# A change to a kernel

A Trainium2 kernel in Tile. Each change is traced through the code before it is run; then its result is given, and at the end why.

## The inputs

From the reference program:

~~~python
D_MODEL = 1024
BATCH = 1
SEQ = 1024
DEPTH = 1
CHUNK = 64
D_MIX = D_MODEL
NORM_EPS = 1e-5
GLA_HEADS = 4
GLA_WIDTH = 3 * D_MIX // 8
GLA_DV = GLA_WIDTH // GLA_HEADS
GLA_DK = GLA_DV // 2
GLA_GATE_RANK = 16
GLA_GATE_TEMP = 16.0
RET_HEADS = 4
RET_WIDTH = 3 * D_MIX // 8
RET_DV = RET_WIDTH // RET_HEADS
RET_DK = RET_DV // 2
ROPE_BASE = 10000.0
S5_WIDTH = D_MIX - GLA_WIDTH - RET_WIDTH
S5_GROUP_DIM = 16
S5_GROUPS = S5_WIDTH // S5_GROUP_DIM
S5_STATE = 64
N_EXPERTS = 32
TOP_K = 4
D_FF = D_MODEL
SWIGLU_LIMIT = 7.0
SWIGLU_ALPHA = 1.702
EXPERT_BLOCK = 128
IN_SIZES = (GLA_HEADS * GLA_DK, GLA_HEADS * GLA_DK, GLA_WIDTH, GLA_WIDTH, GLA_GATE_RANK,
            RET_HEADS * RET_DK, RET_HEADS * RET_DK, RET_WIDTH, RET_WIDTH, S5_WIDTH)
IN_COLS = sum(IN_SIZES)
kernel_name = 'hybrid_gla_retnet_s5_moe_adaln'
_first_inputs = setup_inputs
_narrow_inputs = setup_inputs
~~~

The reference program's inputs, by name, type and shape:

~~~text
x: float32 [1, 1024, 1024]
c: float32 [1, 1024]
norm1_w: float32 [1, 1024]
norm2_w: float32 [1, 1024]
w_mod: float32 [1, 1024, 6144]
b_mod: float32 [1, 6144]
w_in: float32 [1, 1024, 2576]
gla_w_a2: float32 [1, 16, 192]
gla_b_a: float32 [1, 192]
gla_norm_w: float32 [1, 384]
ret_norm_w: float32 [1, 384]
s5_a_re: float32 [1, 16, 64]
s5_a_im: float32 [1, 16, 64]
s5_log_dt: float32 [1, 16]
s5_b_re: float32 [1, 16, 64, 16]
s5_b_im: float32 [1, 16, 64, 16]
s5_c_re: float32 [1, 16, 16, 64]
s5_c_im: float32 [1, 16, 16, 64]
s5_d: float32 [1, 256]
s5_w_glu: float32 [1, 256, 256]
s5_b_glu: float32 [1, 256]
w_out: float32 [1, 1024, 1024]
router_w: float32 [1, 1024, 32]
router_b: float32 [1, 32]
w_up: float32 [1, 32, 1024, 2048]
b_up: float32 [1, 32, 2048]
w_down: float32 [1, 32, 1024, 1024]
b_down: float32 [1, 32, 1024]
final_norm_w: float32 [1024]
~~~

## The kernel

This version passes the check below. Parts that the changes do not touch are left out, as marked.

~~~python
import math
from contextlib import ExitStack
import numpy as np
import concourse.bass as bass
import concourse.tile as tile
from concourse import mybir
from concourse.bass import ds
from concourse._compat import with_exitstack
F32 = mybir.dt.float32
F16 = mybir.dt.float16
I32 = mybir.dt.int32
U32 = mybir.dt.uint32
AF = mybir.ActivationFunctionType
OP = mybir.AluOpType
AX = mybir.AxisListType
D = 1024
T = 1024
NT = T // 128
EPS = 1e-5
SW = 256.0
SX = 4.0
UN = 1.0 / (SW * SX)
GH, DK, DV = 4, 48, 96
# ... lines 24 to 27 left out
NE = 32
TOPK = 4
STRIDE = 1152
SG, SP, SH, SL = 16, 64, 16, 8
SN = T // SL
CAPS = [210, 192, 182, 174, 168, 164, 160, 158, 154, 150, 148, 146, 142, 140, 138, 136,
# ... lines 34 to 36 left out
ORDER = [r for q in range(15) for r in (29 - q, q)] + [30, 31]
BANKS = {"j": 2, "g": 3, "s": 2, "o": 1}
CST = {}
def _constants():
    cols = {}
    parts = []
    at = 0
    def add(name, a):
        nonlocal at
# ... lines 46 to 49 left out
        cols[name] = (at, a.shape[1])
        at += a.shape[1]
        parts.append(a)
# ... lines 53 to 63 left out
    CST["first"] = at
# ... lines 65 to 76 left out
    add("thr", (np.array(CAPS)[:, None] + 128 * np.arange(8)[None, :]).reshape(1, -1))
# ... lines 78 to 84 left out
def _rope():
# ... lines 86 to 91 left out
    ks = np.tile(1.0 / dec, (NT, 1))[:, :, None] * DK ** -0.5
    both = []
    for f in (np.cos(ang), np.sin(ang)):
        both.append(np.concatenate([f[:, None, :] * qs, f[:, None, :] * ks], axis=1).reshape(T, 192))
# ... lines 96 to 102 left out
def build(ctx, tc, A, out, dbg=None):
    nc = tc.nc
    V, S, G, PE, SY = nc.vector, nc.scalar, nc.gpsimd, nc.tensor, nc.sync
    dbg = dbg or {}
    MULT, ADD, SUB, MIN, MAX = OP.mult, OP.add, OP.subtract, OP.min, OP.max
# ... lines 108 to 111 left out
    def pst(shape=(128, 512), dt=F32, tag="g"):
        return ps.tile(list(shape), dt, name=f"ps_{tag}", bufs=BANKS[tag])
# ... lines 114 to 116 left out
    SY.dma_start(C[:, 0:W0], A["consts"][:, 0:W0])
# ... lines 118 to 138 left out
    idtab = dram.tile([NE * STRIDE, 2], I32, name="idtab")
# ... lines 140 to 145 left out
    def split(hi, lo, src, scale):
        S.activation(hi, src, AF.Copy, scale=scale)
        V.scalar_tensor_tensor(lo, src, scale, hi, op0=MULT, op1=SUB)
# ... lines 149 to 164 left out
    w_mod, w_in, w_out, xs_in = A["w_mod"][0], A["w_in"][0], A["w_out"][0], A["x"][0]
# ... lines 166 to 171 left out
    def load_next(n=1):
        for _ in range(n):
            if blocks:
                src, k, cols, nk = blocks.pop(0)
                w = early.pop(0) if early and len(staged_w) >= 4 else wst.tile([128, 1152], F32, name="wst")
                width = sum(c1 - c0 for c0, c1 in cols)
                w3 = w[:, 0:nk * width].rearrange("p (k n) -> p k n", k=nk)
                at = 0
                for c0, c1 in cols:
                    SY.dma_start(w3[:, :, at:at + c1 - c0],
                                 src[k * 128:(k + nk) * 128, c0:c1].rearrange("(k p) n -> p k n", p=128))
                    at += c1 - c0
                staged_w.append(w)
    def want(src, *cols, nk=1):
        blocks.extend((src, k, cols, nk) for k in range(0, 8, nk))
# ... lines 187 to 189 left out
    want(w_in, (C_SU, C_SU + 256), (C_GA, C_GA + 16), nk=4)
    want(w_in, (0, GLA_COLS))
    for k in range(8):
        blocks.append((w_in, k, ((C_RQ, C_RQ + RET_COLS),), 1))
        blocks.append((w_mod, k, ((2048, 3072),), 1))
    want(w_mod, (3072, 4096))
    for k in OUT_ORDER:
        blocks.append((w_out, k, ((0, D),), 1))
    want(w_mod, (4096, 5120))
    want(w_mod, (5120, 6144))
    def small(name, shape=(128, SG)):
        return s5p.tile(list(shape), F32, name=name)
    def temp(name, shape=(128, SG)):
        return s5t.tile(list(shape), F32, name=name)
    NV = 72
    vrow = temp("vrow", [NV, 128])
    for r0, src in ((0, A["b_mod"]), (48, A["c"]), (56, A["norm1_w"]), (64, A["norm2_w"])):
        n = src.shape[1] // 128
        SY.dma_start(vrow[r0:r0 + n, :], src.rearrange("o (k p) -> (o k) p", p=128))
# ... lines 209 to 217 left out
    for q, nm in enumerate(("s5_a_re", "s5_a_im")):
        G.dma_start(nat[:, q], A[nm][0][:, None, :].to_broadcast([16, 2, SP]))
    dt = temp("dt")
    G.dma_start(dt, row_bcast(A["s5_log_dt"][0], SG))
# ... lines 222 to 236 left out
    G.dma_start(wa2[0:16, :], A["gla_w_a2"][0])
    G.dma_start(wa2[16:17, :], A["gla_b_a"])
    def load_rest():
        br, bi = (A[n][0].rearrange("g p h -> p g h") for n in ("s5_b_re", "s5_b_im"))
        for t, r, b in ((X1, 0, br), (X1, 64, bi), (X2, 0, bi), (X2, 64, br)):
            SY.dma_start(t[r:r + 64], b)
        for fl in range(2):
            for q in range(2):
                SY.dma_start(cn[:, :, fl, q, :], A[("s5_c_re", "s5_c_im")[q ^ fl]][0].rearrange(
                    "(m g) h p -> (g h) m p", m=2))
        SY.dma_start(b2, A["s5_b_glu"].rearrange("o (m p) -> (o m) p", p=128))
        SY.dma_start(drow.rearrange("p g h -> p (g h)"), row_bcast(A["s5_d"][0], 256, 16))
        yield
        SY.dma_start(C[:, W0:W], A["consts"][:, W0:W])
        yield
        SY.dma_start(wglu, A["s5_w_glu"][0].rearrange("(k p) n -> p k n", p=128))
        nb = STRIDE // 128
# ... lines 254 to 267 left out
    S.activation(cond, vec[:, 48:56], AF.Exp, scale=-1.0)
    V.tensor_scalar(cond, cond, 1.0, None, op0=ADD)
# ... lines 270 to 311 left out
    def mod_block(b):
        ac = pBc["pB"].tile([128, 1024], F32, name="ac")
        G.memset(ac, 0.0)
        SY.dma_start(ac[0:1, :], A["b_mod"][0:1, b * 1024:(b + 1) * 1024])
# ... lines 316 to 320 left out
    def mod_rows(ac):
        for q in range(2):
            p = pst(tag="og"[q])
            PE.matmul(p, ones, ac[:, q * 512:(q + 1) * 512], start=True, stop=True)
            yield slice(q * 512, (q + 1) * 512), p
# ... lines 326 to 333 left out
    def precise_exp(x, name, shape):
        k, q = temp(name + "k", shape), temp(name + "q", shape)
        V.tensor_scalar(x, x, -87.0, 88.0, op0=MAX, op1=MIN)
# ... lines 337 to 339 left out
        V.tensor_scalar(k, k, MAGIC, None, op0=SUB)
# ... lines 341 to 353 left out
        e = s5t.tile(list(shape), I32, name=name + "e")
        V.tensor_scalar(e, k, 127.0, float(2 ** 23), op0=ADD, op1=MULT)
        yield
        V.tensor_tensor(x, q, e.bitcast(F32), op=MULT)
# ... lines 358 to 367 left out
        V.tensor_tensor(dt, dt, dtm, op=MULT)
# ... lines 369 to 380 left out
        V.tensor_tensor(LM, LM, LMm, op=MULT)
# ... lines 382 to 384 left out
    def s5_turn():
# ... lines 386 to 390 left out
        V.tensor_scalar(kk, kk, MAGIC, None, op0=SUB)
# ... lines 392 to 399 left out
        V.tensor_scalar(th, yy, 1536.0, None, op0=ADD)
        yield
        V.tensor_scalar(th, th, 1536.0, None, op0=SUB)
        yield
        V.tensor_tensor(tl, yy, th, op=SUB)
# ... lines 405 to 410 left out
        V.tensor_tensor(xm, bm(th), mv, op=MULT)
        yield
        V.tensor_scalar(x2m, xm, MAGIC, None, op0=ADD)
        yield
        V.tensor_scalar(x2m, x2m, MAGIC, None, op0=SUB)
        yield
        V.tensor_tensor(xm, xm, x2m, op=SUB)
        yield
        V.tensor_tensor(x2m, bm(tl), mv, op=MULT)
        yield
        V.tensor_tensor(xm, xm, x2m, op=ADD)
# ... lines 422 to 424 left out
        V.tensor_tensor(x2m, xm, xm, op=MULT)
# ... lines 426 to 435 left out
        V.scalar_tensor_tensor(sn1, sn1, 1.0, xm, op0=ADD, op1=MULT)
        yield
        V.tensor_scalar(cs1, cs1, 1.0, None, op0=ADD)
# ... lines 439 to 452 left out
    def s5_tables(b, B):
        sn1, cs1 = turn["s"], turn["c"]
        gs = slice(4 * b, 4 * b + 4)
        def over(x, lo, n):
            y = x[:, gs, lo:lo + n]
            return (y[:, :, None, :] if n == 16 else y[:, :, :, None]).to_broadcast([128, 4, 8, 16])
        cb, sb, ca, sa = over(cs1, 9, 16), over(sn1, 9, 16), over(cs1, 25, 8), over(sn1, 25, 8)
        for nm, pairs, op in (("cos", ((cb, ca), (sb, sa)), SUB), ("sin", ((sb, ca), (cb, sa)), ADD)):
            t = s5w.tile([128, 512], F32, name=nm)
# ... lines 462 to 467 left out
            B[nm] = t
    def s5_weights():
        are, aim = lam[:, 0, :], lam[:, 1, :]
        den, t16, fr, fi, nr = (temp(n) for n in ("den", "t16", "fr", "fi", "nr"))
        V.tensor_tensor(den, are, are, op=MULT)
        V.tensor_tensor(t16, aim, aim, op=MULT)
        V.tensor_tensor(den, den, t16, op=ADD)
# ... lines 475 to 480 left out
        V.tensor_tensor(fr, nr, are, op=MULT)
        V.tensor_tensor(t16, ni, aim, op=MULT)
        V.tensor_tensor(fi, ni, are, op=MULT)
        V.tensor_tensor(tb2, nr, aim, op=MULT)
        yield
        V.tensor_tensor(fr, fr, t16, op=ADD)
        V.tensor_tensor(fi, fi, tb2, op=SUB)
        V.tensor_tensor(fr, fr, den, op=MULT)
        V.tensor_tensor(fi, fi, den, op=MULT)
# ... lines 490 to 494 left out
        V.tensor_tensor(bb, X1, b16(fr), op=MULT)
        V.tensor_tensor(bp, X1, b16(fi), op=MULT)
        yield
        V.tensor_tensor(tb, X2, b16(fi), op=MULT)
        V.tensor_tensor(bb, bb, tb, op=ADD)
        yield
        V.tensor_tensor(tb, X2, b16(fr), op=MULT)
        V.tensor_tensor(bp, bp, tb, op=SUB)
# ... lines 503 to 530 left out
    def transpose16(src, dst, eng, tag):
        p = pst((128, 1024), F16, tag)
        for k in range(8):
            PE.transpose(p[:, k * 128:(k + 1) * 128], src[:, k * 128:(k + 1) * 128], id16)
# ... lines 535 to 543 left out
        S.activation(junk, x, AF.Square, accum_out=ss)
# ... lines 545 to 550 left out
    def n1_norm(i):
        if i < NT:
            xr, r = sums.pop(i)
            S.activation(xr, xt[i], AF.Copy, scale=r)
# ... lines 555 to 561 left out
    def n1_scale(i):
        if i < NT:
            hd = hds[i] = p1.tile([128, 8, 128], F32, name="hd")
            for q, p in enumerate(hp.pop(i)):
                if i:
                    ks = slice(4 * q, 4 * q + 4)
                    V.tensor_tensor(hd[:, ks], p.rearrange("p (k t) -> p k t", k=4),
                                    ab1[:, 0, ks, None].to_broadcast([128, 4, 128]), op=MULT)
                    G.tensor_tensor(hd[:, ks], hd[:, ks], ab1[:, 1, ks, None].to_broadcast([128, 4, 128]), op=ADD)
# ... lines 571 to 575 left out
    def n1_split(i, eng=G, parts=1):
        if i < NT:
            hd = hds.pop(i)
            hT = ht1[i] = p1.tile([128, 2, 8, 128], F16, name="hTa", bufs=3)
            for q in range(parts):
                ks = slice(q * 8 // parts, (q + 1) * 8 // parts)
                S.copy(hT[:, 0, ks], hd[:, ks])
                eng.tensor_tensor(hT[:, 1, ks], hd[:, ks], hT[:, 0, ks], op=SUB)
# ... lines 584 to 586 left out
    def n1_proj(i, mid=lambda: None):
# ... lines 588 to 593 left out
        S.activation(gaT[0:16, :], z[0:16, 256:384], AF.Copy, scale=UN)
        mid()
        p = pst(tag="j")
        for m in range(2):
            for k in range(8):
                ms = slice(m * 128, (m + 1) * 128)
                mm3(p[:, ms], wsu[:, 0, k, ms], wsu[:, 1, k, ms], hT[:, 0, k, :], hT[:, 1, k, :],
                    m == 0 and k == 0, m == 1 and k == 7)
        PE.matmul(z[:, 0:192], gaT[0:17, :], wa2, start=True, stop=True)
        S.activation(suT[:, :, :, 16 * i:16 * i + 16].rearrange("p m l n -> p m n l"),
                     p[:, 0:256].rearrange("p (m n l) -> p m n l", m=2, l=SL), AF.Copy, scale=UN)
# ... lines 605 to 609 left out
        S.activation(e, e, AF.Exp, scale=-1.0)
        S.activation(e, e, AF.Ln, bias=1.0)
        zp[i] = z, e
    def n1_decay(i):
        if i >= 0:
            z, e = zp.pop(i)
            V.scalar_tensor_tensor(laA[:, i, :, 0:DK], z[:, 0:192].rearrange("p (h d) -> p h d", h=4), 0.0,
                                   e.rearrange("p (h d) -> p h d", h=4), op0=MIN, op1=SUB)
    def split_next(hi, lo, n):
        split(hi, lo, staged_w.pop(0)[:, :n], SW)
        load_next()
    hTs = {}
    def load_hT(i, key=None):
        if i < NT:
            t = front.tile([128, 2, 8, 128], F16, name="hTb", bufs=2)
            SY.dma_start(t.rearrange("p s k t -> p (s k t)"), hT_d[i])
            hTs[i if key is None else key] = t
    def proj_group(hT, w, c0, c1, mid, tag="j"):
        p = pst(tag=tag)
        for k in range(8):
            if k == 4:
                mid()
            PE.matmul(p[:, :c1 - c0], hT[:, 0, k, :], w[:, 0, k, c0:c1], start=k == 0, stop=False,
                      skip_group_check=True)
            PE.matmul(p[:, :c1 - c0], hT[:, 0, k, :], w[:, 1, k, c0:c1], start=False, stop=False,
                      skip_group_check=True)
            PE.matmul(p[:, :c1 - c0], hT[:, 1, k, :], w[:, 0, k, c0:c1], start=False, stop=k == 7,
                      skip_group_check=True)
        return p[:, :c1 - c0]
# ... lines 639 to 662 left out
    for k in (0, 4):
        w = staged_w.pop(0)[:, :1088]
        hi, lo = (wsu[:, q, k:k + 4, :].rearrange("p k n -> p (k n)") for q in range(2))
        S.activation(w, w, AF.Copy, scale=SW)
        S.activation(hi, w, AF.Copy)
        G.tensor_tensor(lo, w, hi, op=SUB)
# ... lines 669 to 714 left out
    s5w = s5c.enter_context(tc.tile_pool(name="s5w", bufs=2))
    p2c = ExitStack()
    p2 = p2c.enter_context(tc.tile_pool(name="p2", bufs=2, side="right"))
    glaT = front.tile([128, 2, 3, T], F16, name="glaT")
    s5T = front.tile([128, 2, 2, T], F16, name="s5T")
    def silu_gate(pool, p, nw):
        e = pool.tile([128, 384], F32, name="ge", bufs=1)
        S.activation(e, p, AF.Tanh, scale=0.5 * UN)
        g = pool.tile([128, 384], F32, name="gx")
        V.scalar_tensor_tensor(g, e, 1.0, p, op0=ADD, op1=MULT)
# ... lines 725 to 739 left out
        G.tensor_tensor(r, r, mhalf, op=OP.pow)
        return mv, r
    def head_norm(pool, o, gate, mv, r, center):
        y = pool.tile([128, 4, DV], F32, name="yh")
        o4 = o.rearrange("p (h v) -> p h v", h=4)
        if center:
            for h in range(4):
                V.tensor_scalar(y[:, h, :], o4[:, h, :], mv[:, h, 0:1], r[:, h:h + 1], op0=SUB, op1=MULT)
# ... lines 748 to 750 left out
        V.tensor_tensor(yf, yf, gate, op=MULT)
# ... lines 752 to 754 left out
    def head_turn(hh, dst):
# ... lines 756 to 759 left out
        S.activation(dst, p[:, 0:768].rearrange("p (q k t) -> p q k t", q=2, k=3), AF.Copy)
    def update_state(Sn, So, P, dec):
        for h in range(4):
            a, r = h // 2, h % 2
            rs, vs_ = slice(64 * r, 64 * r + 64), slice(96 * r, 96 * r + 96)
            dec(Sn[rs, a, vs_], So[rs, a, vs_], P[rs, a * 192 + 96 * r:a * 192 + 96 * r + 96], a, rs, h)
    def persist(pool, name, shape, n=2, eng=None):
        r = []
        for q in range(n):
            t = pool.tile(list(shape), F32, name=f"{name}{q}", bufs=1)
            (eng or G).memset(t, 0.0)
            r.append(t)
        return r
    mask4 = gmask[:, None, :].to_broadcast([128, 4, 128])
    U = s5w.tile([128, SG, SN], F32, name="U", bufs=1)
    TPs = [s5w.tile([128, 4, 128], F32, name=f"TP{q}", bufs=1) for q in range(2)]
    def s5_products(b, B):
        gs = slice(4 * b, 4 * b + 4)
# ... lines 778 to 787 left out
        V.tensor_tensor(INJ, INJ, tg, op=SUB)
# ... lines 789 to 798 left out
        G.tensor_tensor(GE, GE, tg, op=ADD)
# ... lines 800 to 808 left out
        V.tensor_tensor(KS[:, :, 0:16], KS[:, :, 0:16], drow[:, gs, :], op=ADD)
# ... lines 810 to 815 left out
    def s5_scan(b, B):
        gs = slice(4 * b, 4 * b + 4)
        GE, injT = B["GE"], B["injT"]
        p = pst(tag="s")
        for q in range(4):
            PE.matmul(p[:, q * 128:(q + 1) * 128], injT[:, q, :], U[:, 4 * b + q, :],
# ... lines 822 to 829 left out
        V.tensor_tensor(v1, p2_, sinb, op=MULT)
        G.tensor_tensor(vs, vs, cosb, op=MULT)
        yield
        V.tensor_tensor(v1, v1, vs, op=ADD)
        xs = s5w.tile([128, 512], F32, name="xs", bufs=1)
        for q in range(4):
            sl = slice(q * 128, (q + 1) * 128)
# ... lines 837 to 843 left out
        V.tensor_tensor(v2, p3_, sinb, op=MULT)
        G.tensor_tensor(xs, xs, cosb, op=MULT)
        yield
        V.tensor_tensor(xs, xs, v2, op=SUB)
# ... lines 848 to 850 left out
        for q in range(4):
            PE.matmul(p4[:, q * 128:(q + 1) * 128], TP[:, q, :], U[:, 4 * b + q, :],
# ... lines 853 to 862 left out
    def s5_gate():
        yT = s5w.tile([128, SG, SN], F32, name="U", bufs=1).rearrange("p (m l) n -> p m l n", m=2)
        for m in range(2):
            SY.dma_start(yT[:, m], y_d[m * 128:(m + 1) * 128])
        for _ in range(6):
            yield
        dump("yT", yT.rearrange("p m l n -> p (m l n)"))
        gls = []
        def gate_in(q):
            yf = yT[:, q // 2].rearrange("p l n -> p (l n)")[:, (q % 2) * 512:(q % 2) * 512 + 512]
# ... lines 873 to 875 left out
            gls.append((gl, yf))
        def gate_out():
            gl, yf = gls.pop(0)
            S.activation(gl, gl, AF.Tanh, scale=0.044715 * math.sqrt(2.0 / math.pi))
# ... lines 880 to 888 left out
        for m in range(2):
            for hf in range(2):
                ls = slice(hf * 4, hf * 4 + 4)
                p = pst(tag="s")
                for k in range(2):
                    PE.matmul(p, wglu[:, k, m * 128:(m + 1) * 128],
                              yT[:, k, ls, :].rearrange("p l n -> p (l n)"), start=k == 0, stop=k == 1)
                e = s5w.tile([128, 512], F32, name="vs")
                S.activation(e, p, AF.Tanh, bias=bgl[:, m:m + 1], scale=0.25)
                yield
                V.scalar_tensor_tensor(e, e, 1.0, yT[:, m, ls, :].rearrange("p l n -> p (l n)"), op0=ADD, op1=MULT)
                er = e.rearrange("p (l n) -> p n l", l=4)
                dsts = [s5T[:, q, m, :].rearrange("p (n l) -> p n l", l=SL)[:, :, ls] for q in range(2)]
                S.activation(dsts[0], er, AF.Copy, scale=0.25 * SX)
                V.scalar_tensor_tensor(dsts[1], er, 0.25 * SX, dsts[0], op0=MULT, op1=SUB)
# ... lines 904 to 921 left out
    q1s, k1s, kes, mxs = (persist(p2, n, [128, 4, 64]) for n in ("q1", "k1", "ke", "mx"))
# ... lines 923 to 927 left out
    L = {}
    def pr(t, a, rs=slice(0, 128)):
        return t[rs, 2 * a:2 * a + 2, :].rearrange("p h d -> p (h d)")
    def gla_decay(i):
        g = L[i] = {}
# ... lines 933 to 944 left out
        es = g["es"] = p2.tile([128, 4 * DK + 2], F32, name="es")
        S.activation(en.rearrange("p h d -> p (h d)"), c1[:, 0:192], AF.Exp, scale=-1.0 / 16)
        S.activation(ex.rearrange("p q h d -> p (q h d)"), c1[:, 0:384], AF.Exp, scale=1.0 / 16)
        S.activation(es, c2[:, 0:194], AF.Exp, scale=1.0 / 16)
    def gla_qk(i, mid):
        u, g = i % 2, L[i]
# ... lines 951 to 955 left out
        es4 = g["es"][:, 0:192].rearrange("p (h d) -> p h d", h=4)
# ... lines 957 to 961 left out
    def gla_gate(i, mid):
        p = gpj.pop("g") if i == 0 else proj_group(hTs[i], wA, C_GG, C_GA, mid)
        L[i]["gate"] = silu_gate(p2, p, gnw)
    def gla_v(i, mid):
        p = gpj.pop("v") if i == 0 else proj_group(hTs[i], wA, C_GV, C_GG, mid)
        v = L[i]["v"] = p2.tile([128, 384], F32, name="v")
        S.activation(v, p, AF.Copy, scale=UN)
    def gla_turn(i):
        u, g = i % 2, L[i]
        tk, tq = pst(tag="o"), pst()
        tk3 = tk[:, 0:384].rearrange("p (a b t) -> p a b t", a=2, b=3)
        for a in range(2):
            PE.transpose(tk3[:, a, 0:3:2, :], pr(k1s[u], a), ident)
            PE.transpose(tk3[:, a, 1, :], pr(mxs[u], a, slice(0, 64)), ident[0:64, 0:64])
        for a in range(2):
            PE.transpose(tq[:, a * 192:a * 192 + 128], pr(q1s[u], a), ident)
            PE.transpose(tq[:, a * 192 + 128:a * 192 + 192], pr(mxs[u], a, slice(64, 128)), ident[64:128, 64:128])
# ... lines 979 to 981 left out
        for r in range(2):
            rs = slice(64 * r, 64 * r + 64)
# ... lines 984 to 986 left out
    def gla_scores(i):
        u, kT, qbd = i % 2, L[i]["kT"], qbds[i % 2]
# ... lines 989 to 1004 left out
    def outer(ks, v):
        P = pst()
        for a in range(2):
            PE.matmul(P[:, a * 192:a * 192 + 192], ks(a), v[:, a * 192:a * 192 + 192], start=a == 0,
                      stop=a == 1, skip_group_check=True)
        return P
    def gla_out(i):
        u, g = i % 2, L[i]
        So, Sn = Sg[u], Sg[1 - u]
        if i + 1 < NT:
            P = outer(lambda a: pr(kes[u], a), g["v"])
            es = g["es"]
            update_state(Sn, So, P, lambda o_, s_, p_, a, rs, h: V.scalar_tensor_tensor(
                o_, s_, es[rs, 192 + a:193 + a], p_, op0=MULT, op1=ADD))
        attend(g, g["q2T"], So, scs[u], g["v"])
        g["mv"], g["r"] = head_stats(p2, g["o"][:, 0:384], False)
    def gla_norm(i):
        g = L[i]
        g["hh"] = head_norm(p2, g["o"][:, 0:384], g["gate"], g["mv"], g["r"], False)
    def gla_end(i):
        head_turn(L[i]["hh"], glaT[:, :, :, i * 128:(i + 1) * 128])
    pBc = {}
    def open_ret():
# ... lines 1028 to 1036 left out
        SY.dma_start(pBc["rope"].rearrange("p c h d -> p (c h d)"), A["rope"][0:128].rearrange("t c d -> t (c d)"))
    def ret_rope(i, p, rope):
# ... lines 1039 to 1045 left out
        V.tensor_tensor(qk[:, :, 0:24], m[:, 0, :, 0, :], m[:, 1, :, 1, :], op=SUB)
        V.tensor_tensor(qk[:, :, 24:48], m[:, 1, :, 0, :], m[:, 0, :, 1, :], op=ADD)
    def weights2():
# ... lines 1049 to 1059 left out
        for sl, p in mod_rows(ac):
            S.activation(pBc["g1s"][:, sl], p, AF.Copy, scale=UN)
# ... lines 1062 to 1065 left out
        for sl, p in mod_rows(ac):
            S.activation(pBc["sh2"][:, sl], p, AF.Copy, scale=SX)
            yield
    G.dma_start(gnw, row_bcast(A["gla_norm_w"][0], 384))
    for l in range(SL):
        r = SL - 1 - l
        SY.dma_start(U[16 * r:16 * r + 16], su_d[:, l, :].rearrange("(g h) n -> h g n", h=SH))
# ... lines 1073 to 1148 left out
    def load_rope(i):
        if i < NT:
            R[i] = {"rope": p3.tile([128, 2, 8, 24], F32, name="rope")}
            SY.dma_start(R[i]["rope"].rearrange("p c h d -> p (c h d)"),
                         A["rope"][i * 128:(i + 1) * 128].rearrange("t c d -> t (c d)"))
    R[0] = {}
    SY.dma_start(rnw, row_bcast(A["ret_norm_w"][0], 384))
    load_rope(1)
    SY.dma_start(rw, A["router_w"][0].rearrange("(k p) e -> p k e", p=128))
    SY.dma_start(rb, row_bcast(A["router_b"][0], NE))
# ... lines 1159 to 1162 left out
    def ret_gate(i, mid, p=None):
        R[i]["gate"] = silu_gate(p3, proj_group(hTs[i], wB, 768, 1152, mid) if p is None else p, rnw)
    def ret_v(i, mid, p=None):
        p = proj_group(hTs[i], wB, 384, 768, mid) if p is None else p
        v = R[i]["v"] = p3.tile([128, 384], F32, name="vr")
        S.activation(v, p, AF.Copy, scale=UN)
    def ret_turn(i):
# ... lines 1170 to 1175 left out
        for r in range(2):
            rs = slice(64 * r, 64 * r + 64)
# ... lines 1178 to 1196 left out
    def ret_norm(i):
        g = R[i]
        g["hh"] = head_norm(p3, g["o"][:, 0:384], g["gate"], g["mv"], g["r"], True)
# ... lines 1200 to 1202 left out
    def mix(op, src, k, kk_, sl, first, last):
        hi, lo = src[:, 0, k, sl], src[:, 1, k, sl]
        for q in range(2):
            cs = slice(q * 512, (q + 1) * 512)
            PE.matmul(op[q], hi, wO[:, 0, kk_, cs], start=first, stop=False, skip_group_check=True)
            PE.matmul(op[q], hi, wO[:, 1, kk_, cs], start=False, stop=False, skip_group_check=True)
        for q in range(2):
            cs = slice(q * 512, (q + 1) * 512)
            PE.matmul(op[q], lo, wO[:, 0, kk_, cs], start=False, stop=last, skip_group_check=True)
    def out_a(i, tag="s", mid=lambda: None):
        g = O[i]
        sl = slice(i * 128, (i + 1) * 128)
# ... lines 1215 to 1220 left out
    def out_mm(i):
        g, rT = O[i], R[i]["rT"]
        for q in range(2):
            cs = slice(q * 512, (q + 1) * 512)
# ... lines 1225 to 1228 left out
    def out_last(i, mid):
# ... lines 1230 to 1234 left out
        cols = [slice(q * 512, (q + 1) * 512) for q in range(2)]
        for q, cs in enumerate(cols):
# ... lines 1237 to 1248 left out
        for cs in cols:
            V.tensor_tensor(hl[:, 1, cs], u[:, cs], hl[:, 0, cs], op=SUB)
# ... lines 1251 to 1254 left out
    def out_b(i):
        g = O[i]
        sl = slice(i * 128, (i + 1) * 128)
        for k in range(3):
            mix(g["op"], R[i]["rT"], k, 3 + k, slice(0, 128), False, k == 2)
        x1 = g["x1"] = p3.tile([128, D], F32, name="x1")
        for q in range(2):
            cs = slice(q * 512, (q + 1) * 512)
# ... lines 1263 to 1268 left out
    def out_norm(i, parts=0):
# ... lines 1270 to 1277 left out
        cols = [slice(q * D // max(parts, 1), (q + 1) * D // max(parts, 1)) for q in range(max(parts, 1))]
# ... lines 1279 to 1282 left out
        for cs in cols:
            eng.tensor_tensor(hl[:, 1, cs], hd[:, cs], hl[:, 0, cs], op=SUB)
# ... lines 1285 to 1298 left out
    def out_route(i, tag="o"):
# ... lines 1300 to 1310 left out
        V.max(out=m8, in_=lg)
        V.max_index(out=i8, in_max=m8, in_values=lg)
        sm = g["sm"] = p3.tile([128, 16], F32, name="sm")
        V.tensor_scalar(sm[:, 8:9], m8[:, 0:1], -1.0, None, op0=MULT)
        S.activation(sm[:, 0:4], m8[:, 0:4], AF.Exp, bias=sm[:, 8:9], accum_out=sm[:, 9:10])
# ... lines 1316 to 1320 left out
        with nc.allow_low_precision(reason="counts up to 4"):
# ... lines 1322 to 1326 left out
    def out_place(i):
# ... lines 1328 to 1332 left out
        V.tensor_tensor(cnt_h, cnt_h, m16, op=ADD)
# ... lines 1334 to 1336 left out
        V.scalar_tensor_tensor(dest, sm[:, 4:8], float(STRIDE), sm[:, 10:14], op0=MULT, op1=ADD)
        for k in range(TOPK):
# ... lines 1339 to 1341 left out
            for s in scattered:
                tc.declare_no_dep(st.ins, s.ins, reason="every choice has a row of its own")
            scattered.append(st)
    def weights3():
        SY.dma_start(a2, row_bcast(A["norm2_w"][0], D))
# ... lines 1347 to 1448 left out
    mc = mctx.enter_context(tc.tile_pool(name="mc", bufs=1))
    stg = mctx.enter_context(tc.tile_pool(name="stg", bufs=NSTG))
    whl = mctx.enter_context(tc.tile_pool(name="whl", bufs=LOOK + 1))
    mx = mctx.enter_context(tc.tile_pool(name="mx", bufs=2))
    def tpt(shape=(128, 512), dt=F32):
        return tpp.tile(list(shape), dt, name="tp")
    SS = SW * SX
    SA = 16.0
    with tc.manual_schedule():
        bf = mc.tile([NE, 3 * D], F32, name="bf")
        SY.dma_start(bf[:, 0:2 * D], A["b_up"][0])
        SY.dma_start(bf[:, 2 * D:3 * D], A["b_down"][0])
# ... lines 1461 to 1471 left out
        V.tensor_tensor(r1, r1, r2, op=ADD)
        rank = mc.tile([NE, 1], F32, name="rank")
        V.tensor_reduce(rank, r1, op=ADD, axis=AX.X)
# ... lines 1475 to 1485 left out
        nbf = mc.tile([1, NE, 8], F32, name="nbf")
        V.tensor_tensor(nbf, ordf[:, NE:2 * NE, None].to_broadcast([1, NE, 8]),
                        cc("thr", 1).rearrange("p (r j) -> p r j", j=8), op=OP.is_gt)
        tot = mc.tile([1, 1], F32, name="tot")
        V.tensor_reduce(tot, nbf.rearrange("p r j -> p (r j)"), op=ADD, axis=AX.X)
        nbi = mc.tile([1, 1], I32, name="nbi")
        V.tensor_copy(nbi, tot)
        BALL = mc.tile([128, NE, 24], F32, name="BALL")
        g2s = mc.tile([128, 8], F32, name="g2s")
        V.tensor_scalar(g2s, g2c, 1.0 / (SW * SA), None, op0=MULT)
        fw = mc.tile([128, D], F32, name="fw")
    def bias_low(q):
        cs = slice(q * D, (q + 1) * D)
        G.tensor_tensor(bhl[:, 1, cs], bf[:, cs], bhl[:, 0, cs], op=SUB)
    def bias_table(g):
        p = tpt()
        for q in range(12):
            m = g * 12 + q
            for z in range(2):
                PE.matmul(p[:, q * NE:(q + 1) * NE], bhl[:, z, m * 128:(m + 1) * 128], P16,
                          start=q == 0 and z == 0, stop=q == 11 and z == 1, skip_group_check=True)
        for q0 in (0, 4, 8):
            m0 = g * 12 + q0
            dst = BALL[:, :, m0:m0 + 4].rearrange("p r m -> p m r")
            src = p[:, q0 * NE:(q0 + 4) * NE].rearrange("p (m r) -> p m r", m=4)
            if m0 < 8:
                V.tensor_scalar(dst, src, SS, None, op0=MULT)
            elif m0 < 16:
                V.tensor_scalar(dst, src, SS, SS, op0=MULT, op1=ADD)
            else:
# ... lines 1516 to 1533 stand in the diff
            row = self.get_row(q)
            for j, (r0, c) in enumerate(self.rows):
                t = mx.tile([c, 2], I32, name=f"ids{j}", bufs=5)
                ld = q.dma_start(t, idtab[ds(row + r0, c), :])
                for s in after:
                    tc.add_manual_dep(ld.ins, s.ins.name, mybir.DependencyInfo(mybir.DependencyClass.Sync, mybir.DependencyReason.DATA),
                                      reason="every entry of the table")
                self.ids.append(t)
        def gather(self):
            self.xr = []
            for j, (r0, c) in enumerate(self.rows):
                x = mx.tile([c, 2 * D], F16, name=f"xr{j}", bufs=2)
                G.indirect_dma_start(out=x, out_offset=None, in_=h2s[:, :],
                                     in_offset=bass.IndirectOffsetOnAxis(ap=self.ids[j][:, 0:1], axis=0))
                self.xr.append(x)
            self.xT = mx.tile([128, 16, self.n], F16, name="xT")
        def turn_x(self):
            def piece(j, q):
                r0, c = self.rows[j]
                p = tpt((128, 8, c), F16)
                for k in range(8):
                    kk_ = q * 8 + k
                    PE.transpose(p[:, k, :], self.xr[j][:, kk_ * 128:(kk_ + 1) * 128], id16[0:c, 0:c])
                S.copy(self.xT[:, q * 8:q * 8 + 8, r0:r0 + c], p)
            return [(0 + 2 * j + q, lambda j=j, q=q: piece(j, q)) for j in range(len(self.rows)) for q in range(2)]
# ... lines 1559 to 1586 stand in the diff
            b = m // self.x.per
            o = (m % self.x.per) * n
            return self.ac[:, b, o:o + n]
        def matmul(self, k, h, l):
            x = self.x
            if self.ac is None:
                self.ac = acp.tile([128, 3, 512], F32, name="ac")
            if self.kind == "D":
                xh, xl = x.aT[:, 0, k, :], x.aT[:, 1, k, :]
            else:
                xh, xl = x.xT[:, k, :], x.xT[:, 8 + k, :]
            for m in range(self.nm):
                o = (k % self.nk * self.nm + m) * 128
                ms = slice(o, o + 128)
                dst = self.loc(m)
                PE.matmul(dst, h[:, ms], xh, start=k == 0 and m % x.per == 0, stop=False, skip_group_check=True)
# ... lines 1603 to 1639 stand in the diff
                x.yT = mx.tile([128, 8, x.n], F32, name="yT", bufs=1)
            def evac(q):
                for i, m in enumerate(self.ms):
                    b = i // x.per
                    if b // 2 != q:
                        continue
                    S.activation(x.yT[:, m, :], self.loc(i), AF.Identity, scale=g2s[:, m:m + 1], bias=x.bias(16 + m))
            ps_ = [(q, lambda q=q: evac(q)) for q in range(2)]
            if self.ms[-1] != 7:
                return ps_
            yr = {}
            def rows(j, q):
                r0, c = x.rows[j]
                if q == 0:
                    yr[j] = mx.tile([c, D], F32, name=f"yr{j}", bufs=1)
                y = yr[j]
                p = tpt()
                for m in range(4):
                    PE.transpose(p[0:c, m * 128:(m + 1) * 128], x.yT[:, q * 4 + m, r0:r0 + c], ident)
                S.activation(y[:, q * 512:(q + 1) * 512], p[0:c, :], AF.Copy, scale=x.ids[j][:, 1:2].bitcast(F32))
                if q == 1:
                    G.indirect_dma_start(out=acc_d[:, :],
                                         out_offset=bass.IndirectOffsetOnAxis(ap=x.ids[j][:, 0:1], axis=0),
                                         in_=y, in_offset=None, compute_op=ADD)
            if x.final:
                return ps_ + [(3, lambda: x.final(x))]
            return ps_ + [(3 + 2 * j + q, lambda j=j, q=q: rows(j, q)) for j in range(len(x.rows)) for q in range(2)]
    def split_w(w):
        h = whl.tile([128, 1024], F16, name="wh")
        l = whl.tile([128, 1024], F16, name="wl")
        S.activation(h, w, AF.Copy, scale=SW)
        V.scalar_tensor_tensor(l, w, SW, h, op0=MULT, op1=SUB)
        return h, l
    def run_phases(seq, extra_tasks, look, nst, first=(), ahead=None):
        steps = [(pi, k) for pi in range(len(seq)) for k in range(0, 8, seq[pi].nk)]
        n = len(steps)
        staged, halves = {}, {}
        def do_dma(s):
            if s < n:
                pi, k = steps[s]
                staged[s] = seq[pi].dma(k)
        def do_split(s):
            if s < n:
                halves[s] = split_w(staged.pop(s))
        ahead = ahead or (lambda left: look)
        nxt = look
        for s in range(min(n, look + nst)):
            do_dma(s)
            if s >= nst:
                do_split(s - nst)
            for at, t in first:
                if s - nst == at:
                    t()
        for s, (pi, k) in enumerate(steps):
            if k == 0:
                tasks = (seq[pi - 1].epilogue() if pi else []) + extra_tasks.get(pi, [])
            h, l = halves.pop(s)
            for q in range(k, k + seq[pi].nk):
                for slot, t in tasks:
                    if slot == q:
                        t()
                seq[pi].matmul(q, h, l)
            while nxt <= s + ahead(n - s):
                do_split(nxt)
                nxt += 1
            do_dma(s + look + nst)
        for _, t in seq[-1].epilogue():
            t()
# ... lines 1708 to 1714 stand in the diff
        def load(self, i):
            x = self.x[i] = stg.tile([128, D], F32, name="wf")
            SY.dma_start(x, acc_d[i * 128:(i + 1) * 128, :])
        def square(self, i):
            junk = mx.tile([128, D], F32, name="yr1", bufs=1)
            ss = mx.tile([128, 1], F32, name="fs", bufs=NT)
            S.activation(junk, self.x[i], AF.Square, accum_out=ss)
            G.tensor_scalar(ss, ss, 1.0 / D, EPS, op0=MULT, op1=ADD)
            G.tensor_tensor(ss, ss, mhalf[:, 0:1], op=OP.pow)
            self.r[i] = ss
        def store(self, i):
            x = self.x[i]
            V.scalar_tensor_tensor(x, x, self.r[i], fw, op0=MULT, op1=MULT)
            SY.dma_start(out[i * 128:(i + 1) * 128, :], x)
    class LastRows:
        def gather(self, x):
            c = x.n
            self.x = stg.tile([128, D], F32, name="wf")[0:c, :]
            G.indirect_dma_start(out=self.x, out_offset=None, in_=acc_d[:, :],
                                 in_offset=bass.IndirectOffsetOnAxis(ap=x.ids[0][:, 0:1], axis=0))
        def finish(self, x):
            c = x.n
            ids = x.ids[0]
            z = stg.tile([128, D], F32, name="wf")[0:c, :]
            junk = mx.tile([128, D], F32, name="yr1", bufs=1)
            y = self.y = mx.tile([c, D], F32, name="ly", bufs=1)
            ss = mx.tile([128, 2], F32, name="ls", bufs=1)[0:c, :]
            for q in range(2):
                p = tpt()
                cs = slice(q * 512, (q + 1) * 512)
                for m in range(4):
                    PE.transpose(p[0:c, m * 128:(m + 1) * 128], x.yT[:, q * 4 + m, :], ident)
# ... lines 1747 to 1751 left out
            for q in range(2):
                cs = slice(q * 512, (q + 1) * 512)
# ... lines 1754 to 1756 left out
    with tc.manual_schedule():
        ex = [make(r) for r in ORDER]
# ... lines 1759 to 1766 left out
        for j, x in enumerate(ex):
            if j + 1 < NE:
                nx = ex[j + 1]
                extra_tasks.setdefault(len(seq) - 1 if j else 0, []).append((0 if j else 3, nx.gather))
            if j + 2 < NE:
                extra_tasks.setdefault(len(seq), []).append((5, ex[j + 2].load_ids))
            seq += x.phases("A")
            if j + 1 < NE:
                extra_tasks.setdefault(len(seq) - 1 if j else len(seq), []).append(nx)
# ... lines 1776 to 1778 left out
        extra_tasks.setdefault(2, []).append((4, lambda: SY.dma_start(fw, row_bcast(A["final_norm_w"], D))))
        extra_tasks.setdefault(len(seq) - 1, []).extend([(7, lambda i=i: fin.load(i)) for i in range(NT)] + [(7, lambda: last.gather(ex[-1]))])
# ... lines 1781 to 1789 left out
        ex[-1].final = finish
        extra_tasks = {k: [t for z in v for t in (z.turn_x() if isinstance(z, Expert) else [z])]
# ... lines 1792 to 1794 left out
    with tc.If(over > 0):
        G.indirect_dma_start(out=acc_d[:, :], out_offset=bass.IndirectOffsetOnAxis(ap=ex[-1].ids[0][:, 0:1], axis=0),
                             in_=last.y, in_offset=None)
        bias_d = dram.tile([NE, 128, 24], F32, name="bias_d")
        for r in range(NE):
            SY.dma_start(bias_d[r], BALL[:, r, :])
        val = mc.tile([1, 4, 256], F32, name="oval")
        v8 = [val[:, q, :].rearrange("p (r j) -> p r j", j=8) for q in range(4)]
        V.tensor_tensor_scan(val[:, 0, :], ones[0:1, 0:1].to_broadcast([1, 256]),
                             nbf.rearrange("p r j -> p (r j)"), 0.0, op0=MULT, op1=ADD)
        V.tensor_tensor(val[:, 0, :], val[:, 0, :], nbf.rearrange("p r j -> p (r j)"), op=MULT)
        V.tensor_copy(v8[1], ordf[:, 0:NE, None].to_broadcast([1, NE, 8]))
        V.scalar_tensor_tensor(v8[2], v8[1], float(STRIDE), cc("thr", 1).rearrange("p (r j) -> p r j", j=8),
                               op0=MULT, op1=ADD)
        V.tensor_copy(v8[3], cc("iota", 1)[:, 0:NE, None].to_broadcast([1, NE, 8]))
        vb = mc.tile([64, 4, 256], F32, name="ovb")
        for q in range(4):
            p = tpt()
            PE.matmul(p[0:64, 0:256], ones[0:1, 0:64], val[:, q, :], start=True, stop=True)
            V.tensor_copy(vb[:, q, :], p[0:64, 0:256])
        V.tensor_scalar(vb[:, 0, :], vb[:, 0, :], -1.0, cc("pcol", 64), op0=ADD, op1=OP.is_equal)
        oc = mc.tile([64, 3], F32, name="ocol")
        ol = mc.tile([1, 3, 64], I32, name="olist")
        p = tpt()
        for q in range(3):
            V.tensor_tensor(vb[:, q + 1, :], vb[:, q + 1, :], vb[:, 0, :], op=MULT)
            V.tensor_reduce(oc[:, q:q + 1], vb[:, q + 1, :], op=ADD, axis=AX.X)
            PE.transpose(p[0:1, q * 64:(q + 1) * 64], oc[:, q:q + 1], ident[0:64, 0:64])
        V.tensor_copy(ol.rearrange("p q s -> p (q s)"), p[0:1, 0:192])
        with tc.For_i(0, over, 1) as bi:
            e = SY.value_load(ol[0:1, 0, ds(bi, 1)], min_val=0, max_val=NE - 1)
            row = SY.value_load(ol[0:1, 1, ds(bi, 1)], min_val=0, max_val=(NE - 1) * STRIDE + T)
# ... lines 1827 to 1833 stand in the diff
                t()
            run_phases(x.phases("A") + x.phases("B") + x.phases("D"), {}, 3, 2)
            fin = FinalNorm()
            for i in range(NT):
                fin.load(i)
                fin.square(i)
                fin.store(i)
    mctx.close()
_INS = ['x', 'c', 'norm1_w', 'norm2_w', 'w_mod', 'b_mod', 'w_in', 'gla_w_a2', 'gla_b_a', 'gla_norm_w', 'ret_norm_w',
        's5_a_re', 's5_a_im', 's5_log_dt', 's5_b_re', 's5_b_im', 's5_c_re', 's5_c_im', 's5_d', 's5_w_glu', 's5_b_glu',
        'w_out', 'router_w', 'router_b', 'w_up', 'b_up', 'w_down', 'b_down', 'final_norm_w']
def extra():
    return {"consts": _CARR, "rope": _RARR}
def kernel(**inputs):
    import concourse.bacc as bacc
    from concourse.bass_utils import run_bass_kernel_spmd
    nc = bacc.Bacc("TRN2", target_bir_lowering=False, num_devices=1)
    arrays, aps = {}, {}
    for name, a in [(n, inputs[n]) for n in _INS] + list(extra().items()):
        a = np.ascontiguousarray(a)
        arrays[f"in_{name}_dram"] = a
        aps[name] = nc.dram_tensor(f"in_{name}_dram", a.shape, mybir.dt.from_np(a.dtype), kind="ExternalInput").ap()
    out = nc.dram_tensor("out_0_dram", (T + 128, D), F32, kind="ExternalOutput").ap()
    with tile.TileContext(nc) as tc:
        build(tc, aps, out)
    r = run_bass_kernel_spmd(nc, [arrays], core_ids=[0])
    return r.results[0]["out_0_dram"][0:T].reshape(1, T, D)
~~~

## The check

Each version is built for the chip and then run in the instruction-level simulator with its race detector on. The run must end, and the outputs must be finite and agree with the reference within bounds. A version can fail by a data race, a semaphore race, a deadlock, NaN or inf, wrong values, a read of memory that it has not written, or a refusal by the build. The simulator fills memory that was never written with NaN and refuses most reads of bytes that still belong to an earlier tile. Tile gives a tile its slot at its first write; tiles of one tag take their slots in the order in which the code first writes them, while other ready work may be reordered; a deadlock over slots is found when the kernel is built. The race detector takes semaphore waits and drains, with what follows from them, as order. Queue order serves between TensorE's matmuls and transposes, except in the row-tile case below; on another engine it does not order a compute instruction's write after an earlier compute instruction's read, whatever the distance. It also counts as data races, when nothing orders them, two engines on one PSUM bank and 32-partition quadrant, reads included; two matmuls from different row tiles of one tiling mode into one bank and quadrant; and two Pool instructions in which different Q7 cores both read or both write the same 16 partitions, the cores being counted from each operand's start partition. A wait on an engine's compute instruction covers its earlier compute instructions. Most reads of SBUF or PSUM bytes last written under another tensor's name are refused, padding included.

## Change 1, to the kernel above

~~~diff
--- before.py
+++ after.py
@@ -1516,18 +1516,19 @@
                 V.tensor_tensor(dst, src, g2c[:, m0 - 16:m0 - 12, None].to_broadcast([128, 4, NE]), op=MULT)
     w_up, w_down = A["w_up"][0], A["w_down"][0]
     class Expert:
-        def __init__(self, n, e, row, bias, q):
+        def __init__(self, n, e, row, bias, q, tail=False):
             self.n, self.get_e, self.get_row, self.bias, self.q = n, e, row, bias, q
             self.eid = None
             self.rows = [(0, min(n, 128))] + ([(128, n - 128)] if n > 128 else [])
             self.per = 512 // n
-            if 3 * self.per >= 8:
-                self.up = [[0, 1, 2, 3], [4, 5, 6, 7]]
-                self.down = [list(range(8))]
+            every, lo, hi = list(range(8)), [0, 1, 2, 3], [4, 5, 6, 7]
+            fits = 3 * self.per >= 8
+            self.down = [every] if fits else [lo, hi]
+            if fits and not tail:
+                self.up = [[("G", every)], [("L", every)]]
             else:
-                self.up = [[0, 1], [2, 3], [4, 5], [6, 7]]
-                self.down = [[0, 1, 2, 3], [4, 5, 6, 7]]
-            self.aT = self.yT = self.final = None
+                self.up = [[("G", lo), ("L", lo)], [("G", hi), ("L", hi)]]
+            self.aT = self.yT = self.glu = self.final = None
         def load_ids(self, after=(), q=None):
             self.ids = []
             q = q or self.q
@@ -1559,28 +1560,21 @@
         def phases(self, which):
             if which == "D":
                 return [Phase(self, "D", m) for m in self.down]
-            h = len(self.up) // 2
-            return [Phase(self, "U", m) for m in (self.up[:h] if which == "A" else self.up[h:])]
+            return [Phase(self, kind, m) for kind, m in self.up["AB".index(which)]]
     class Phase:
         def __init__(self, x, kind, ms):
             self.x, self.kind, self.ms = x, kind, ms
-            self.nm = len(ms) * (2 if kind == "U" else 1)
+            self.nm = len(ms)
             self.nk = 8 // self.nm
             self.ac = None
         def dma(self, k):
             x, f, nk = self.x, len(self.ms) * 128, self.nk
             if x.eid is None:
                 x.eid = x.get_e()
-            c0 = self.ms[0] * 128
+            c0 = self.ms[0] * 128 + (D if self.kind == "L" else 0)
             w = stg.tile([128, 1024], F32, name="wf")
-            ks = slice(k * 128, (k + nk) * 128)
-            if self.kind == "D":
-                src = w_down[ds(x.eid, 1), ks, c0:c0 + f].rearrange("o (k p) n -> (o p) k n", p=128)
-                SY.dma_start(w.rearrange("p (k n) -> p k n", k=nk), src)
-            else:
-                for q in range(nk):
-                    src = w_up[ds(x.eid, 1), (k + q) * 128:(k + q + 1) * 128, :].rearrange("o p (f n) -> (o p) f n", f=2)
-                    SY.dma_start(w[:, q * 2 * f:(q + 1) * 2 * f].rearrange("p (f n) -> p f n", f=2), src[:, :, c0:c0 + f])
+            src = (w_down if self.kind == "D" else w_up)[ds(x.eid, 1), k * 128:(k + nk) * 128, c0:c0 + f]
+            SY.dma_start(w.rearrange("p (k n) -> p k n", k=nk), src.rearrange("o (k p) n -> (o p) k n", p=128))
             return w
         def loc(self, m):
             n = self.x.n
@@ -1603,37 +1597,49 @@
                 PE.matmul(dst, h[:, ms], xl, start=False, stop=False, skip_group_check=True)
                 PE.matmul(dst, l[:, ms], xh, start=False, stop=k == 7, skip_group_check=True)
         def epilogue(self):
-            return self.act_pieces() if self.kind == "U" else self.y_pieces()
-        def act_pieces(self):
-            x, nf = self.x, len(self.ms)
-            n = x.n
+            return {"G": self.glu_pieces, "L": self.lin_pieces, "D": self.y_pieces}[self.kind]()
+        def halves(self):
+            return [(i, self.ms[i:i + self.nm // 2]) for i in range(0, self.nm, self.nm // 2)]
+        def glu_pieces(self):
+            x, n = self.x, self.x.n
+            def clamp(i, ms):
+                if i == 0:
+                    x.glu = mx.tile([128, self.nm, n], F32, name="eg", bufs=1)
+                for q, m in enumerate(ms):
+                    V.tensor_scalar(x.glu[:, i + q, :], self.loc(i + q), x.bias(m), 7.0 * SS, op0=ADD, op1=MIN)
+            def gate(i, ms):
+                g = x.glu[:, i:i + len(ms)].rearrange("p m n -> p (m n)")
+                s = mx.tile([128, len(ms) * n], F32, name="es", bufs=1)
+                S.activation(s, g, AF.Sigmoid, scale=1.702 / SS)
+                G.tensor_tensor(g, g, s, op=MULT)
+            out = []
+            for q, (i, ms) in enumerate(self.halves()):
+                out += [(q, lambda i=i, ms=ms: clamp(i, ms)), (1 + 2 * q, lambda i=i, ms=ms: gate(i, ms))]
+            return sorted(out, key=lambda t: t[0])
+        def lin_pieces(self):
+            x, n = self.x, self.x.n
             if x.aT is None:
                 x.aT = mx.tile([128, 2, 8, n], F16, name="aT")
-            f0 = self.ms[0]
             t = {}
-            def flat(z):
-                return z.rearrange("p m n -> p (m n)")
-            def glu():
-                g = t["g"] = mx.tile([128, nf, n], F32, name="eg")
-                for m in range(nf):
-                    V.tensor_scalar(g[:, m, :], self.loc(m), x.bias(f0 + m), 7.0 * SS, op0=ADD, op1=MIN)
-            def lin():
-                ln = t["l"] = mx.tile([128, nf, n], F32, name="el")
-                for m in range(nf):
-                    V.tensor_scalar(ln[:, m, :], self.loc(nf + m), x.bias(8 + f0 + m), 8.0 * SS, op0=ADD, op1=MIN)
-            def sig():
-                t["s"] = mx.tile([128, nf, n], F32, name="es", bufs=1)
-                S.activation(flat(t["s"]), flat(t["g"]), AF.Sigmoid, scale=1.702 / SS)
-            def gs():
-                G.tensor_tensor(flat(t["g"]), flat(t["g"]), flat(t["s"]), op=MULT)
-            def prod():
-                V.scalar_tensor_tensor(flat(t["l"]), flat(t["l"]), -6.0 * SS, flat(t["g"]), op0=MAX, op1=MULT)
-            def high():
-                S.activation(flat(x.aT[:, 0, f0:f0 + nf, :]), flat(t["l"]), AF.Copy, scale=SA / (SS * SS))
-            def low():
-                V.scalar_tensor_tensor(flat(x.aT[:, 1, f0:f0 + nf, :]), flat(t["l"]), SA / (SS * SS),
-                                       flat(x.aT[:, 0, f0:f0 + nf, :]), op0=MULT, op1=SUB)
-            return [(0, glu), (1, sig), (1, lin), (2, gs), (3, prod), (4, high), (4, low)]
+            def lin(i, ms):
+                t[i] = mx.tile([128, len(ms), n], F32, name="el")
+                for q, m in enumerate(ms):
+                    V.tensor_scalar(t[i][:, q, :], self.loc(i + q), x.bias(8 + m), 8.0 * SS, op0=ADD, op1=MIN)
+                t[i] = t[i].rearrange("p m n -> p (m n)")
+            def prod(i, ms):
+                V.scalar_tensor_tensor(t[i], t[i], -6.0 * SS, x.glu[:, i:i + len(ms)].rearrange("p m n -> p (m n)"),
+                                       op0=MAX, op1=MULT)
+            def part(q, ms):
+                return x.aT[:, q, ms[0]:ms[0] + len(ms), :].rearrange("p m n -> p (m n)")
+            def high(i, ms):
+                S.activation(part(0, ms), t[i], AF.Copy, scale=SA / (SS * SS))
+            def low(i, ms):
+                V.scalar_tensor_tensor(part(1, ms), t[i], SA / (SS * SS), part(0, ms), op0=MULT, op1=SUB)
+            out = []
+            for q, (i, ms) in enumerate(self.halves()):
+                for at, f in ((0, lin), (1, prod), (2, high), (2, low)):
+                    out.append((q + at, lambda i=i, ms=ms, f=f: f(i, ms)))
+            return sorted(out, key=lambda t: t[0])
         def y_pieces(self):
             x = self.x
             if x.yT is None:
@@ -1708,7 +1714,8 @@
     def make(r):
         def load(eng):
             return eng.value_load(ordi[0:1, r:r + 1], min_val=0, max_val=NE - 1)
-        return Expert(CAPS[r], lambda: load(SY), lambda q: load(q) * STRIDE, lambda m: BALL[:, r, m:m + 1], G)
+        return Expert(CAPS[r], lambda: load(SY), lambda q: load(q) * STRIDE, lambda m: BALL[:, r, m:m + 1], G,
+                      r == ORDER[-1])
     class FinalNorm:
         def __init__(self):
             self.x, self.r = {}, {}
@@ -1827,7 +1834,7 @@
             ri = SY.value_load(ol[0:1, 2, ds(bi, 1)], min_val=0, max_val=NE - 1)
             bt = mx.tile([128, 24], F32, name="bt", bufs=1)
             SY.dma_start(bt, bias_d[ds(ri, 1)].rearrange("o p m -> (o p) m"))
-            x = Expert(128, lambda: e, lambda q: row, lambda m: bt[:, m:m + 1], SY)
+            x = Expert(128, lambda: e, lambda q: row, lambda m: bt[:, m:m + 1], SY, True)
             x.load_ids()
             x.gather()
             for _, t in x.turn_x():
~~~

### Trace

1. Hunks in order.
   - `Expert.__init__`: new `tail`; `self.up` becomes a list of two lists of (kind, ms) pairs; `self.glu` is new; `down` keeps its values.
   - `phases`: returns G and L phases in place of U.
   - `Phase.__init__` and `dma`: `nm = len(ms)`; the column start gains `D` for L; one DMA into `wf`.
   - `epilogue`, `halves`, `glu_pieces`, `lin_pieces`: tags `eg` (now bufs=1), `es`, `el`, `aT`; reads of `ac`.
   - `make` passes `r == ORDER[-1]` as `tail`; the overflow loop passes `True`.

2. Shapes. With n=168, `per` = 3, 3*3 >= 8, so `up = [[("G", every)], [("L", every)]]`, nm=8, nk=1. With n=174 or 210, `per` = 2, so lo/hi pairs, nm=4, nk=2. For the overflow expert, n=128, per=4, tail: lo/hi for up, `every` for down. `loc(7)` with per=3 gives bank 2, offset 168, ending at 336. `loc(3)` with per=2 gives bank 1, offset n, ending at 420 for n=210. All lie inside `[128, 3, 512]`. `start=k == 0 and m % x.per == 0` opens each bank once, on the first matmul there, and the other columns find clear bits, which is the disjoint-column idiom the Trainium skill allows in its PSUM page.

3. DMA. Do the new columns hold the right weights? The old view `"o p (f n) -> (o p) f n", f=2` put gate in columns 0..1023 and linear in 1024..2047. New G every reads 0:1024, L every 1024:2048, L hi 512+1024=1536 up to 2048. The destination is `"p (k n) -> p k n", k=nk`: 1 x 1024 or 2 x 512, always 1024. The matmul uses `o = (k % self.nk * self.nm + m) * 128`: at k=5, m=3, nm=4, nk=2 this is (4+3)*128 = 896, the last 128 columns of the second block. It agrees. In `run_phases`, steps are `range(0, 8, nk)`, so k=0,2,4,6 load pairs. In bounds.

4. The last expert's step count, given that its CAPS entry fits: two old phases of 8 steps against four of 4, both 16. The last expert gains two phases; `len(seq) - 1` is computed after that, so the visible final tasks still land on its last up phase. Lines 1781 to 1789 are left out and cannot be checked.

5. Epilogue of G, nm=8. `halves()` gives (0,[0..3]) and (4,[4..7]). Tasks: slot 0 clamp0; slot 1 gate0, clamp1; slot 3 gate1. `x.glu` is created in clamp0, before gate0 looks it up. clamp writes `x.glu[:, i + q, :]` from `self.loc(i + q)` with `x.bias(m)`; for nm=4 hi, i=2, q=1, m=7: local row 3, bias 7. Gate covers exactly the rows of its clamp. `es` is [128, len*n] and `g` flattens to the same. Pool reads only SBUF operands, so its lack of PSUM access is respected. V reads a single PSUM tensor with an SBUF pointer scalar.

6. Epilogue of L. Slot 0 lin0; slot 1 prod0, lin1; slot 2 high0, low0, prod1; slot 3 high1, low1. prod0 stays after lin0 by its slot, and the sort is stable, so low0 stays after high0. `t[i]` is rebound to a flat view after its writes; prod, high and low use that view. `x.bias(8 + m)` keeps 8..15. `part(q, ms)` uses the global ms[0], while glu uses the local i: for hi, aT rows 4,5 pair with glu rows 0,1. Correct. The arithmetic (min at 7 SS, sigmoid at 1.702/SS, max at -6 SS, factor SA/(SS*SS)) is unchanged.

7. Does `x.glu` still exist with the right contents when prod reads it, with one slot? For a non-fitting expert: G lo's tasks run in L lo; L lo's tasks run in the phase after it; G hi's clamp runs in L hi, at least one phase later. So the second `eg` first write stands after the last prod of lo. In the overflow loop: G lo, L lo, G hi, L hi, D; the lo products finish by slot 2 of G hi, and clamp of hi starts at slot 0 of L hi. The order is one way and no cycle over the slot forms.

8. The main sequence: where does D stand? Lines 1776 to 1778 are left out. If the previous expert's D stands between A and B, G(j) is clamped in D(j-1), L(j) works in A(j+1), and G(j+1) is clamped only in the next phase, D(j) or L lo. The prods of j precede it in each mix of fitting and non-fitting experts. For j=0 with nothing between, G's tasks run in L(0) and L's in A(1). `eg` with one slot closes in every case. Had D followed B directly for every expert, `every` would give high0 at slot 2 while D reads `x.aT[:, 0, 0, :]` at k=0. The printed `phases("A")`/`phases("B")` separation and a `tail` set only for the last expert fit an interposed D; the left-out lines are not guessed further.

9. The tail itself does run D right after L hi. Slot 2 writes aT rows 4,5, slot 3 rows 6,7, and rows 0..3 were written a phase or more earlier. D with nk=1 first reads row 4 at k=4, after `if slot == q: t()` for 0..3. Closed, including the loop expert, whose D is `every` because 3*4 >= 8.

10. `aT` slots (mx, bufs=2). A non-fitting expert writes its lo half while an earlier D may read the other slot; the one before that has finished. A fitting expert without `tail` now first writes aT later than before. `xT`: counts of phases in A stay 1 or 2 for all but the last expert, which has no `nx`, so gather and turn keep their places.

11. Bias readiness. Phase 1 uses bias 0..7, phase 2 slot 0 uses 8..11 and slot 1 uses 12..15. Before, 8..11 were read in phase 1 and 12..15 at slot 1 of phase 2, so no bias is needed earlier than it was.

12. Space, largest cases: `eg` was 2 x 4*168*4 = 5376, now 1 x 8*168*4 = 5376 bytes. `es` stays 2688. `el` stays 2 x 2688. No growth.

13. Races. `es` has one slot: the second sigmoid (ScalarE) must wait for Pool's first product; that is a tile release, given a semaphore. gate0 on Pool and clamp1 on V touch disjoint rows of `eg`. The prods on V read what Pool wrote a phase or more before, within one tracked tile. All operands start at partition 0, so Pool's cores keep their own partitions, and V's pairs of SBUF inputs share a quadrant. PSUM: V reads `ac` of the finished phase; the running phase has another `ac` tile, and two live tiles never share a bank. The old U phase held its bank set until slot 1 (`lin`); the new ones also release by slot 1.

14. Weighing. No fault follows from the printed lines. The riskiest access is D's read of `aT` straight after L hi, closed by slots 2 and 3 preceding k=4; second is the single `eg` slot, closed by prod at slots 1 and 2 preceding the next clamp by a phase. What remains open is the unprinted phase order in the main loop. The forecast is a pass.

Verdict before the run: it passes the check (chance of passing: 87 in 100).

### Result

The version passed the check. It also gave the right result on a Trainium2 chip.

## Why change 1 passed

A near version read memory that it had not written, or went out of bounds:

~~~text
RuntimeError: Attempt to read data for sbuf tensor aT_33114 (id: 3380) accessed memory that's potentially conflicting with
  - aT_31525 (line 1623, id: 3228)
~~~

From that version to this one:

~~~diff
--- before.py
+++ after.py
@@ -1517,17 +1517,16 @@
     w_up, w_down = A["w_up"][0], A["w_down"][0]
     class Expert:
-        def __init__(self, n, e, row, bias, q):
+        def __init__(self, n, e, row, bias, q, tail=False):
             self.n, self.get_e, self.get_row, self.bias, self.q = n, e, row, bias, q
             self.eid = None
             self.rows = [(0, min(n, 128))] + ([(128, n - 128)] if n > 128 else [])
             self.per = 512 // n
-            if 3 * self.per >= 8:
-                every = list(range(8))
+            every, lo, hi = list(range(8)), [0, 1, 2, 3], [4, 5, 6, 7]
+            fits = 3 * self.per >= 8
+            self.down = [every] if fits else [lo, hi]
+            if fits and not tail:
                 self.up = [[("G", every)], [("L", every)]]
-                self.down = [every]
             else:
-                lo, hi = [0, 1, 2, 3], [4, 5, 6, 7]
                 self.up = [[("G", lo), ("L", lo)], [("G", hi), ("L", hi)]]
-                self.down = [lo, hi]
             self.aT = self.yT = self.glu = self.final = None
         def load_ids(self, after=(), q=None):
@@ -1716,5 +1715,6 @@
         def load(eng):
             return eng.value_load(ordi[0:1, r:r + 1], min_val=0, max_val=NE - 1)
-        return Expert(CAPS[r], lambda: load(SY), lambda q: load(q) * STRIDE, lambda m: BALL[:, r, m:m + 1], G)
+        return Expert(CAPS[r], lambda: load(SY), lambda q: load(q) * STRIDE, lambda m: BALL[:, r, m:m + 1], G,
+                      r == ORDER[-1])
     class FinalNorm:
         def __init__(self):
@@ -1835,5 +1835,5 @@
             bt = mx.tile([128, 24], F32, name="bt", bufs=1)
             SY.dma_start(bt, bias_d[ds(ri, 1)].rearrange("o p m -> (o p) m"))
-            x = Expert(128, lambda: e, lambda q: row, lambda m: bt[:, m:m + 1], SY)
+            x = Expert(128, lambda: e, lambda q: row, lambda m: bt[:, m:m + 1], SY, True)
             x.load_ids()
             x.gather()
~~~

The weak place is the last expert, and the overflow expert, where no other expert's phase separates the L products from D. The overflow order is printed: `x.phases("A") + x.phases("B") + x.phases("D")`. L's tasks run inside the next phase, at the slots that `run_phases` matches with `if slot == q`. With `("L", every)`, `high` first runs at slot 2, but D's k=0 matmul reads `x.aT[:, 0, 0, :]` after slot 0 only. That read precedes the tile's first write, so its bytes still belong to an earlier `aT`.

`tail` removes this. L lo's tasks run inside the phase after L lo, which is G hi in the overflow loop, so rows 0 to 3 are written before D begins. L hi's run inside D: rows 4, 5 at slot 2 and rows 6, 7 at slot 3, ahead of k=4, which first reads row 4.

The near version gave every fitting expert `[[("G", every)], [("L", every)]]`, the last and the overflow one included. Its message, a read of `aT_33114` over bytes of `aT_31525`, fits that early read. Which of the two experts it was is not named; likely the last, as it runs first. The deciding rule is the code's slot order together with the checker's refusal of another tile's bytes.

The trace in hindsight. The forecast was right. Step 9 decided it, with the slots set against D's k=4; step 8 had already named the near version's fault, "high0 at slot 2 while D reads `x.aT[:, 0, 0, :]` at k=0".

Step 11 is false in "no bias is needed earlier than it was". For a fitting expert, bias 4..7 was read at slot 0 of the second epilogue and is now read by `clamp` at slot 1 of the first. `bias_table(0)` writes columns 0 to 11 together, and 8..11 were already read at that slot, so no harm follows.

Step 8 rested on the left-out phase order of the main loop, and step 4 on unprinted lines around the final tasks. The pass settles that the main order holds for this kernel.

To carry over. When an epilogue's pieces are delayed into the next phase's slots, find each place where the consumer is that next phase, ends of the sequence and separate loops included, and check that every row's writing slot comes no later than the consumer's first k on that row.
